# Second weight tile split during the norm phase, second projection group started earlier, and padding-only clears in the channel phase

A Trainium2 kernel in raw Bass, reviewed for correctness before it was run.

## The reference

~~~python
import math
import jax, jax.numpy as jnp
from jax import lax
import numpy as np
D_MODEL = 1024
BATCH = 1
SEQ = 256
DEPTH = 1
DEC_BATCH = 1
DEC_SEQ = 1024
PAST_LEN = 128
A_HEADS = 8
A_HEAD_DIM = 64
A_WIDTH = A_HEADS * A_HEAD_DIM
A_CONV = 5
A_CHUNK = 64
B_GROUPS = ((128, 1), (512, 4), (2048, 16))
B_HEADS_PER_GROUP = 4
B_HEADS = B_HEADS_PER_GROUP * len(B_GROUPS)
B_HEAD_DIM = 64
B_WIDTH = B_HEADS * B_HEAD_DIM
B_OUT_WIDTH = B_HEADS_PER_GROUP * B_HEAD_DIM
B_BLOCK = 64
N_EXPERTS = 16
D_EXPERT = 1024
CAPACITY_FACTOR = 2
EPS = 1e-6
NEG = -1e30
SPLIT_POINTS = (3 * A_WIDTH,
                4 * A_WIDTH,
                4 * A_WIDTH + 2 * A_HEADS,
                4 * A_WIDTH + 4 * A_HEADS,
                4 * A_WIDTH + 4 * A_HEADS + 3 * B_WIDTH)
IN_WIDTH = 4 * A_WIDTH + 4 * A_HEADS + 3 * B_WIDTH + 2 * D_MODEL
kernel_name = "hybrid_deltanet_dilated_attn_ec_moe_encoder"
def rmsnorm(x, g):
    xf = x.astype(jnp.float32)
    y = xf * lax.rsqrt(jnp.mean(xf * xf, axis=-1, keepdims=True) + EPS)
    return (y * g.astype(jnp.float32)).astype(x.dtype)
def l2norm(x):
    xf = x.astype(jnp.float32)
    return xf * lax.rsqrt(jnp.sum(xf * xf, axis=-1, keepdims=True) + EPS)
def alibi_slopes():
    return jnp.asarray(2.0 ** (-8.0 * np.arange(1, B_HEADS + 1) / B_HEADS), dtype=jnp.float32)
def centred_depthwise_conv(x, w):
    c = x.shape[-1]
    pad = (A_CONV - 1) // 2
    return lax.conv_general_dilated(x, w.astype(x.dtype)[:, None, :], window_strides=(1,),
                                    padding=[(pad, pad)], dimension_numbers=('NWC', 'WIO', 'NWC'),
                                    feature_group_count=c)
def gated_delta_chunked(q, k, v, g, beta):
    bn, s, h, dk = q.shape
    dv = v.shape[-1]
    n = s // A_CHUNK
    f32 = jnp.float32
    def to_chunks(t):
        return t.astype(f32).reshape(bn, n, A_CHUNK, h, -1).transpose(1, 0, 3, 2, 4)
    qc = to_chunks(q) * (dk ** -0.5)
    kc, vc = to_chunks(k), to_chunks(v)
    gc = g.astype(f32).reshape(bn, n, A_CHUNK, h).transpose(1, 0, 3, 2)
    bc = beta.astype(f32).reshape(bn, n, A_CHUNK, h).transpose(1, 0, 3, 2)
    gcum = jnp.cumsum(gc, axis=-1)
    idx = jnp.arange(A_CHUNK)
    causal = idx[:, None] >= idx[None, :]
    strict = idx[:, None] > idx[None, :]
    decay = jnp.where(causal, jnp.exp(jnp.minimum(gcum[..., :, None] - gcum[..., None, :], 0.0)), 0.0)
    kb = kc * bc[..., None]
    lower = jnp.where(strict, jnp.einsum('nbhcd,nbhed->nbhce', kb, kc) * decay, 0.0)
    tmat = lower + jnp.eye(A_CHUNK, dtype=f32)
    rhs = jnp.concatenate([vc * bc[..., None], kb * jnp.exp(gcum)[..., None]], axis=-1)
    sol = lax.linalg.triangular_solve(tmat, rhs, left_side=True, lower=True, unit_diagonal=True)
    u, w = sol[..., :dv], sol[..., dv:]
    attn_intra = jnp.where(causal, jnp.einsum('nbhcd,nbhed->nbhce', qc, kc) * decay, 0.0)
    def step(state, inp):
        q_i, k_i, u_i, w_i, a_i, g_i = inp
        v_new = u_i - jnp.einsum('bhcd,bhdv->bhcv', w_i, state)
        o = (jnp.einsum('bhcd,bhdv->bhcv', q_i * jnp.exp(g_i)[..., None], state)
             + jnp.einsum('bhce,bhev->bhcv', a_i, v_new))
        g_last = g_i[..., -1]
        state = (state * jnp.exp(g_last)[..., None, None]
                 + jnp.einsum('bhcd,bhcv->bhdv', k_i * jnp.exp(g_last[..., None] - g_i)[..., None], v_new))
        return state, o
    state0 = jnp.zeros((bn, h, dk, dv), f32)
    _, o = lax.scan(step, state0, (qc, kc, u, w, attn_intra, gcum))
    return o.transpose(1, 0, 3, 2, 4).reshape(bn, s, h, dv)
def dilated_window_attention(q, k, v, window, dilation, slopes):
    bn, s, h, dh = q.shape
    side = window // (2 * dilation)
    length = s // dilation
    nb = -(-length // B_BLOCK)
    lp = nb * B_BLOCK
    bd = bn * dilation
    def to_phases(t):
        t = t.astype(jnp.float32).reshape(bn, length, dilation, h, dh).transpose(0, 2, 1, 3, 4)
        return jnp.pad(t.reshape(bd, length, h, dh), ((0, 0), (0, lp - length), (0, 0), (0, 0)))
    def neighbours(t):
        tb = jnp.pad(t, ((0, 0), (B_BLOCK, B_BLOCK), (0, 0), (0, 0))).reshape(bd, nb + 2, B_BLOCK, h, dh)
        return jnp.concatenate([tb[:, :-2], tb[:, 1:-1], tb[:, 2:]], axis=2)
    qb = to_phases(q).reshape(bd, nb, B_BLOCK, h, dh)
    kb = neighbours(to_phases(k))
    vb = neighbours(to_phases(v))
    qpos = jnp.arange(nb)[:, None] * B_BLOCK + jnp.arange(B_BLOCK)[None, :]
    kpos = (jnp.arange(nb)[:, None] - 1) * B_BLOCK + jnp.arange(3 * B_BLOCK)[None, :]
    delta = kpos[:, None, :] - qpos[:, :, None]
    valid = (jnp.abs(delta) <= side) & (kpos[:, None, :] >= 0) & (kpos[:, None, :] < length)
    dist = (jnp.abs(delta) * dilation).astype(jnp.float32)
    scores = (jnp.einsum('bnqhd,bnkhd->bhnqk', qb, kb) * (dh ** -0.5)
              - slopes[:, None, None, None] * dist)
    scores = jnp.where(valid, scores, NEG)
    lse = jax.nn.logsumexp(scores, axis=-1)
    p = jnp.exp(scores - lse[..., None])
    o = jnp.einsum('bhnqk,bnkhd->bnqhd', p, vb).reshape(bd, lp, h, dh)[:, :length]
    lse = lse.transpose(0, 2, 3, 1).reshape(bd, lp, h)[:, :length]
    o = o.reshape(bn, dilation, length, h, dh).transpose(0, 2, 1, 3, 4).reshape(bn, s, h, dh)
    lse = lse.reshape(bn, dilation, length, h).transpose(0, 2, 1, 3).reshape(bn, s, h)
    return o, lse
def token_mixer(hn, w_in, conv_w, a_log, dt_bias, a_norm, w_proj_a, w_proj_b, w_out):
    bn, s, _ = hn.shape
    dt = hn.dtype
    proj = jnp.einsum('bsd,dc->bsc', hn, w_in)
    qkv_a, z, beta_raw, alpha_raw, qkv_b, gates = jnp.split(proj, SPLIT_POINTS, axis=-1)
    qkv_a = jax.nn.silu(centred_depthwise_conv(qkv_a, conv_w))
    qa, ka, va = [t.reshape(bn, s, A_HEADS, A_HEAD_DIM) for t in jnp.split(qkv_a, 3, axis=-1)]
    qa, ka = l2norm(qa), l2norm(ka)
    beta = jax.nn.sigmoid(beta_raw.astype(jnp.float32)).reshape(bn, s, 2, A_HEADS)
    g = (-jnp.exp(a_log.astype(jnp.float32))
         * jax.nn.softplus(alpha_raw.astype(jnp.float32).reshape(bn, s, 2, A_HEADS) + dt_bias.astype(jnp.float32)))
    o_fwd = gated_delta_chunked(qa, ka, va, g[:, :, 0], beta[:, :, 0])
    flip = lambda t: jnp.flip(t, axis=1)
    o_bwd = flip(gated_delta_chunked(flip(qa), flip(ka), flip(va), flip(g[:, :, 1]), flip(beta[:, :, 1])))
    oa = rmsnorm(o_fwd + o_bwd, a_norm) * jax.nn.silu(z.astype(jnp.float32).reshape(bn, s, A_HEADS, A_HEAD_DIM))
    ya = jnp.einsum('bsc,cd->bsd', oa.reshape(bn, s, A_WIDTH).astype(dt), w_proj_a)
    qb, kb, vb = [t.reshape(bn, s, B_HEADS, B_HEAD_DIM) for t in jnp.split(qkv_b, 3, axis=-1)]
    slopes = alibi_slopes()
    outs, lses = [], []
    for gi, (window, dilation) in enumerate(B_GROUPS):
        hs = slice(gi * B_HEADS_PER_GROUP, (gi + 1) * B_HEADS_PER_GROUP)
        o_g, lse_g = dilated_window_attention(qb[:, :, hs], kb[:, :, hs], vb[:, :, hs], window, dilation, slopes[hs])
        outs.append(o_g)
        lses.append(lse_g)
    weights = jax.nn.softmax(jnp.stack(lses, axis=0), axis=0)
    ob = jnp.sum(weights[..., None] * jnp.stack(outs, axis=0), axis=0)
    yb = jnp.einsum('bsc,cd->bsd', ob.reshape(bn, s, B_OUT_WIDTH).astype(dt), w_proj_b)
    gate_a, gate_b = jnp.split(jax.nn.sigmoid(gates), 2, axis=-1)
    return jnp.einsum('bsd,de->bse', gate_a * ya + gate_b * yb, w_out)
def expert_choice_ffn(hn, w_router, w_gate, w_up, w_down):
    bn, s, d = hn.shape
    t = bn * s
    cap = (CAPACITY_FACTOR * t) // N_EXPERTS
    xt = hn.reshape(t, d)
    aff = jax.nn.softmax(jnp.einsum('td,de->te', xt, w_router).astype(jnp.float32), axis=-1)
    gate, idx = lax.top_k(aff.T, cap)
    xe = xt[idx]
    hdn = jax.nn.silu(jnp.einsum('ecd,edf->ecf', xe, w_gate)) * jnp.einsum('ecd,edf->ecf', xe, w_up)
    ye = jnp.einsum('ecf,efd->ecd', hdn, w_down) * gate[..., None].astype(hn.dtype)
    y = jnp.zeros_like(xt).at[idx.reshape(-1)].add(ye.reshape(-1, d))
    return y.reshape(bn, s, d)
def run_trunk(x, norm_mix, w_in, conv_w, a_log, dt_bias, a_norm, w_proj_a, w_proj_b, w_out,
              norm_ffn, w_router, w_gate, w_up, w_down, norm_final):
    for l in range(DEPTH):
        x = x + token_mixer(rmsnorm(x, norm_mix[l]), w_in[l], conv_w[l], a_log[l], dt_bias[l], a_norm[l],
                            w_proj_a[l], w_proj_b[l], w_out[l])
        x = x + expert_choice_ffn(rmsnorm(x, norm_ffn[l]), w_router[l], w_gate[l], w_up[l], w_down[l])
    return rmsnorm(x, norm_final)
def setup_inputs(seed: int = 0) -> dict:
    key = jax.random.key(seed)
    ks = jax.random.split(key, 20)
    f32 = jnp.float32
    nrm = lambda k, shape, scale: jax.random.normal(k, shape, f32) * scale
    dt0 = jnp.exp(jax.random.uniform(ks[6], (DEPTH, 2, A_HEADS), f32, math.log(1e-3), math.log(1e-1)))
    return {
        "x_prompt": nrm(ks[0], (BATCH, SEQ, D_MODEL), 1.0),
        "x_sample": nrm(ks[1], (DEC_BATCH, DEC_SEQ, D_MODEL), 1.0),
        "norm_mix": 1.0 + nrm(ks[2], (DEPTH, D_MODEL), 0.02),
        "w_in": nrm(ks[3], (DEPTH, D_MODEL, IN_WIDTH), D_MODEL ** -0.5),
        "conv_w": nrm(ks[4], (DEPTH, A_CONV, 3 * A_WIDTH), A_CONV ** -0.5),
        "a_log": jnp.log(jax.random.uniform(ks[5], (DEPTH, 2, A_HEADS), f32, 1.0, 16.0)),
        "dt_bias": dt0 + jnp.log(-jnp.expm1(-dt0)),
        "a_norm": 1.0 + nrm(ks[7], (DEPTH, A_HEAD_DIM), 0.02),
        "w_proj_a": nrm(ks[8], (DEPTH, A_WIDTH, D_MODEL), A_WIDTH ** -0.5),
        "w_proj_b": nrm(ks[9], (DEPTH, B_OUT_WIDTH, D_MODEL), B_OUT_WIDTH ** -0.5),
        "w_out": nrm(ks[10], (DEPTH, D_MODEL, D_MODEL), D_MODEL ** -0.5),
        "norm_ffn": 1.0 + nrm(ks[11], (DEPTH, D_MODEL), 0.02),
        "w_router": nrm(ks[12], (DEPTH, D_MODEL, N_EXPERTS), D_MODEL ** -0.5),
        "w_gate": nrm(ks[13], (DEPTH, N_EXPERTS, D_MODEL, D_EXPERT), D_MODEL ** -0.5),
        "w_up": nrm(ks[14], (DEPTH, N_EXPERTS, D_MODEL, D_EXPERT), D_MODEL ** -0.5),
        "w_down": nrm(ks[15], (DEPTH, N_EXPERTS, D_EXPERT, D_MODEL), D_EXPERT ** -0.5),
        "norm_final": 1.0 + nrm(ks[16], (D_MODEL,), 0.02),
    }
def reference(x_prompt, x_sample, norm_mix, w_in, conv_w, a_log, dt_bias, a_norm, w_proj_a, w_proj_b,
              w_out, norm_ffn, w_router, w_gate, w_up, w_down, norm_final):
    y_prompt = run_trunk(x_prompt, norm_mix, w_in, conv_w, a_log, dt_bias, a_norm, w_proj_a, w_proj_b, w_out,
                         norm_ffn, w_router, w_gate, w_up, w_down, norm_final)
    y_sample = run_trunk(x_sample, norm_mix, w_in, conv_w, a_log, dt_bias, a_norm, w_proj_a, w_proj_b, w_out,
                         norm_ffn, w_router, w_gate, w_up, w_down, norm_final)
    return (y_prompt, y_sample)
_drawn_inputs = setup_inputs
def setup_inputs(seed=0):
    import zlib
    import numpy as np
    out = dict(_drawn_inputs(seed))
    spreads = {}
    factors = {'norm_mix': 2.969, 'a_norm': 4.656, 'norm_ffn': 3.375, 'norm_final': 2.861}
    for name, (base, spread) in spreads.items():
        noise = np.random.default_rng([zlib.crc32(name.encode()), seed]).standard_normal(out[name].shape)
        drawn = base * np.exp(spread * noise) if base else spread * noise
        out[name] = __import__('jax').numpy.asarray(drawn.astype(out[name].dtype))
    for name, factor in factors.items():
        out[name] = (out[name] * factor).astype(out[name].dtype)
    return out
~~~

## The kernel before

This version passed the check below.

Parts that the change does not touch are left out, as marked.

~~~python
from contextlib import ExitStack, contextmanager
from dataclasses import dataclass
import numpy as np
import concourse.bass as bass
from concourse import mybir
ALU = mybir.AluOpType
ACT = mybir.ActivationFunctionType
F32 = mybir.dt.float32
U32 = mybir.dt.uint32
AX = mybir.AxisListType
P = 128
D = 1024
KT = D // P
TS, TP = 1024, 256
T = TS + TP
NT = T // P
CHUNKS = ((0, 512), (512, 512), (1024, 256))
CONV = 5
RAW = T + 6
EPS = 1e-6
A_TILES = 12
TOK_COLS = 3360
TOK_BLOCK = 336
TOK_BLOCKS = TOK_COLS // TOK_BLOCK
@contextmanager
def signals(nc):
    held = []
    def signal(name):
        held.append(nc.alloc_semaphore(name))
# ... lines 30 to 33 left out
HEADS, HD = 8, 64
CH = 64
STEPS = T // CH
S_STEPS = TS // CH
# ... lines 38 to 45 left out
F32R = mybir.dt.float32r
def rest(dve, out, whole, rounded):
    return dve.tensor_tensor(out, whole, rounded.bitcast(F32), ALU.subtract)
def multiply_split(pe, out, stationary, moving, first, last):
    pairs = ((0, 0), (0, 1), (1, 0))
# ... lines 51 to 54 left out
class ChannelWeights:
    whole: object
    rounded: object
    rest: object
    loaded: list
    rounded_done: object
    split_done: object
    wide: object
    proj_done: object
LN_AND_EXP = "natural_log_exp_and_others"
CHUNK_TILES = 4
def channel_weights(nc, ctx):
    sb = lambda n, d: ctx.enter_context(nc.sbuf_tensor(n, [P, 2, KT, P], d))
    sem = nc.alloc_semaphore
    return ChannelWeights(sb("ch_w", F32), sb("ch_w_rounded", F32R), sb("ch_w_rest", F32R), [sem(f"ch_w_ready{b}") for b in range(2)], sem("ch_w_rounded"), sem("ch_w_split"),
                          ctx.enter_context(nc.psum_tensor("ch_wide", [P, 2, 2, 512], F32)), sem("ch_proj_done"))
def project_rows(pe, out, weights, b, moving, ks):
    for k in ks:
        mm = multiply_split(pe, out, (weights.rounded[:, b, k, :], weights.rest[:, b, k, :]), (moving[0][:, k], moving[1][:, k]), k == 0, k == KT - 1)
    return mm
def phase_norm(nc, io, nT, nT_lo, ident, weights, spare):
    with ExitStack() as ctx:
        sb = lambda n, s, d=F32: ctx.enter_context(nc.sbuf_tensor(n, s, d))
        ps = lambda n, s: ctx.enter_context(nc.psum_tensor(n, s, F32))
        sem = ctx.enter_context(signals(nc))
        SPARE_TILES = 3
# ... lines 81 to 89 left out
        GROUPED = [(0,), (1,), *((t, t + 1) for t in range(2, NT, 2))]
# ... lines 91 to 100 left out
        xt_done = sem("p1_xt")
        rounded = sem("p1_rounded")
        rest_done = sem("p1_rest_done")
        with nc.Block() as block:
            @block.sync
            def _(sp):
                def load_weights(c):
                    sp.dma_start(weights.whole[:, c], io["w_ch"][c]).then_inc(weights.loaded[c], 16)
                for t in range(NT):
                    sp.dma_start(x_tile(t), io["x"][t * P:(t + 1) * P]).then_inc(x_in[t], 16)
                    if t == 0:
                        sp.dma_start(gain[:], io["norm_mix"].partition_broadcast(P)).then_inc(const_in, 16)
                        sp.dma_start(ident[:], io["ident"]).then_inc(const_in, 16)
                    if t == 2:
                        load_weights(0)
                load_weights(1)
            @block.gpsimd
            def _(pool):
                pool.memset(root_in[:], 1.0).then_inc(root_ready, 1)
            @block.scalar
            def _(act):
                def square(t):
                    act.wait_ge(x_in[t], 16)
                    if t:
                        act.wait_ge(sumsq, t)
                    act.activation(sq[:], x_tile(t), ACT.Square, accum_out=ss[:, 0, t:t + 1]).then_inc(sumsq, 1)
# ... lines 127 to 129 left out
                def round_tile(t):
                    for h in range(2):
                        act.wait_ge(xt_done, 2 * t + h + 1)
                        act.copy(nT[:, 4 * h:4 * h + 4, bass.ds(t * P, P)], px[:, t % 2, h, :].rearrange("p (k t) -> p k t", k=4)).then_inc(rounded, 1)
                act.wait_ge(root_ready, 1)
                act.activation(root_in[:], root_in[:], ACT.Sqrt).then_inc(root_loaded, 1)
# ... lines 136 to 138 left out
                root(1)
                for t in range(2, NT):
                    square(t)
                    if t >= 3:
                        round_tile(t - 3)
                        if t % 2 == 1:
                            root(group_of[t])
                    if t == 4:
                        act.wait_ge(weights.loaded[0], 16)
                        act.copy(weights.rounded[:, 0], weights.whole[:, 0]).then_inc(weights.rounded_done, 1)
                for t in range(NT - 3, NT):
                    round_tile(t)
                act.wait_ge(root_loaded, 1)
            @block.vector
            def _(dve):
                def inverse(g):
                    dve.wait_ge(sumsq, GROUPED[g][-1] + 1)
                    dve.tensor_scalar(ss[:, 1, group(g)], ss[:, 0, group(g)], 1.0 / D, EPS, ALU.mult, ALU.add).then_inc(mean_done, 1)
                    dve.wait_ge(mean_done, g + 1)
                    dve.reciprocal(ss[:, 1, group(g)], ss[:, 1, group(g)]).then_inc(inv_done, 1)
                def normalise(t):
                    dve.wait_ge(rstd_done, group_of[t] + 1)
                    if t >= 2:
                        dve.wait_ge(xt_done, 2 * (t - 2) + 2)
                    dve.scalar_tensor_tensor(out=xn[:, t % 2, :], in0=x_tile(t), scalar=ss[:, 2, t:t + 1], in1=gain[:], op0=ALU.mult, op1=ALU.mult).then_inc(xn_done, 1)
                def split(t):
                    for h in range(2):
                        here = lambda a: a[:, 4 * h:4 * h + 4, bass.ds(t * P, P)]
                        dve.wait_ge(rounded, 2 * t + h + 1)
                        rest(dve, here(nT_lo), px[:, t % 2, h, :].rearrange("p (k t) -> p k t", k=4), here(nT)).then_inc(rest_done, 1)
                inverse(0)
                dve.wait_ge(const_in, 32)
                normalise(0)
                inverse(1)
                normalise(1)
                for t in range(NT):
                    if t % 2 == 0 and t + 2 < NT:
                        inverse(group_of[t + 2])
                    split(t)
                    if t + 2 < NT:
                        normalise(t + 2)
                    if t == 2:
                        dve.wait_ge(weights.rounded_done, 1)
                        rest(dve, weights.rest[:, 0], weights.whole[:, 0], weights.rounded[:, 0]).then_inc(weights.split_done, 1)
            @block.tensor
            def _(pe):
                def first_rows(j, ks):
                    cols = slice(512 * j, 512 * j + 512)
                    mm = project_rows(pe, weights.wide[:, 0, j], weights, 0, (nT[:, :, cols], nT_lo[:, :, cols]), ks)
                    if ks[-1] == KT - 1:
                        mm.then_inc(weights.proj_done, 1)
                pe.wait_ge(const_in, 32)
                for t in range(NT):
                    pe.wait_ge(xn_done, t + 1)
                    for h in range(2):
                        if t >= 2:
                            pe.wait_ge(rest_done, 2 * t + h - 3)
                        for k in range(4):
                            mm = pe.transpose(px[:, t % 2, h, k * P:(k + 1) * P], xn[:, t % 2, (4 * h + k) * P:(4 * h + k + 1) * P], ident[:])
                        mm.then_inc(xt_done, 1)
                    if t == CHUNK_TILES:
                        pe.wait_ge(weights.split_done, 1)
                        pe.wait_ge(rest_done, 2 * CHUNK_TILES)
                    if CHUNK_TILES <= t < 2 * CHUNK_TILES:
                        first_rows(0, range(2 * (t - CHUNK_TILES), 2 * (t - CHUNK_TILES) + 2))
                pe.wait_ge(rest_done, 4 * CHUNK_TILES)
                first_rows(1, range(KT))
CH_TILES = 24
GAP = T + 2
PAD = 64
QK_COLS = PAD + TS + PAD + TP + PAD
GROUPS = (1, 4, 16)
def phase_channels(nc, io, dr, nT, nT_lo, ident, weights, tokens):
    with ExitStack() as ctx:
        sb = lambda n, s, d=F32: ctx.enter_context(nc.sbuf_tensor(n, s, d))
        ps = lambda n, s: ctx.enter_context(nc.psum_tensor(n, s, F32))
        sem = ctx.enter_context(signals(nc))
        wbuf, w_hi, w_lo = weights.whole, weights.rounded, weights.rest
        taps = sb("ch_taps", [P, A_TILES, CONV])
        power = sb("ch_power", [P, A_TILES])
        headsum = sb("ch_headsum", [P, P])
        raw = sb("ch_raw", [P, 2, RAW])
        conv = sb("ch_conv", [P, GAP])
        act_out = sb("ch_act", [P, 2, GAP])
        sq = sb("ch_sq", [P, GAP])
        rn = sb("ch_rn", [P, GAP])
        kn = sb("ch_kn", [P, 2, GAP])
        tok = sb("ch_tok", [P, 2, NT, P])
        perm = tokens.stage.rearrange("p t c -> p (t c)")[:, 0:2 * QK_COLS].rearrange("p (b c) -> p b c", b=2)
        eps = sb("ch_eps", [P, 1])
        wide = weights.wide
        tail = ps("ch_tail", [P, 512])
        aux = ps("ch_aux", [P, 3, 512])
        w_ready, w_rounded, w_split = weights.loaded, weights.rounded_done, weights.split_done
        const_ready = sem("ch_const_ready")
        pads_ready = sem("ch_pads_ready")
        proj_done = weights.proj_done
        raw_done = sem("ch_raw_done")
        conv_step = sem("ch_conv_step")
# ... lines 238 to 248 left out
        KN_STORES = 4
        def region(b, j):
            return wide[:, b, j, :] if j < 2 else tail[:, 0:CHUNKS[2][1]]
        with nc.Block() as block:
            @block.sync
            def _(sp):
# ... lines 255 to 268 left out
                with sp.Fori(1, A_TILES // 2 + 1) as i:
                    for b in range(2):
                        load(2 * i + b, b)
                        store(2 * i + b - 2, b)
                with sp.Fori(A_TILES // 2 + 1, CH_TILES // 2) as i:
                    for b in range(2):
                        load(2 * i + b, b)
                sp.dma_start(tokens.whole[:], io["w_tok"][0]).then_inc(tokens.loaded, 16)
                for b in range(2):
                    sp.wait_ge(kn_out[b], KN_STORES * 16 * A_TILES // 2)
            @block.gpsimd
            def _(pool):
                pool.memset(raw[:], 0.0).then_inc(pads_ready, 1)
                pool.memset(rn[:], 0.0).then_inc(pads_ready, 1)
                pool.memset(eps[:], EPS).then_inc(pads_ready, 1)
                pool.memset(perm[:], 0.0).then_inc(pads_ready, 1)
                def store(c, b, i):
                    pool.wait_ge(tok_done, 3 * c + 3)
                    pool.dma_start(dr["qkv_tok"][:, bass.ds(c * P, P)].rearrange("(t p) c -> p t c", p=P), tok[:, b]).then_inc(tok_out[b], 16)
                walk(pool, A_TILES, 0, store)
                def store_permuted(c, b):
                    pool.wait_ge(raw_done, 3 * c + 3)
                    pool.dma_start(dr["qk_att"][bass.ds((c - A_TILES) * P, P), :], perm[:, b]).then_inc(perm_out[b], 16)
                with pool.Fori(A_TILES // 2, CH_TILES // 2 - 1) as i:
                    for b in range(2):
                        store_permuted(2 * i + b, b)
                store_permuted(CH_TILES - 2, 0)
                rows = dr["qk_att"][(CH_TILES - 1 - A_TILES) * P:]
                for done, cols in ((2, slice(0, PAD + TS)), (3, slice(PAD + TS, QK_COLS))):
                    pool.wait_ge(raw_done, 3 * (CH_TILES - 1) + done)
                    pool.dma_start(rows[:, cols], perm[:, 1, cols]).then_inc(tokens.rows_stored, 16)
                for b in range(2):
                    pool.wait_ge(tok_out[b], 16 * A_TILES // 2)
                    pool.wait_ge(perm_out[b], 16 * ((CH_TILES - A_TILES) // 2 - b))
            @block.tensor
            def _(pe):
                def project(c, b, i, j):
# ... lines 306 to 311 left out
                    at, n = CHUNKS[j]
                    project_rows(pe, region(b, j)[:, 0:n], weights, b, (nT[:, :, at:at + n], nT_lo[:, :, at:at + n]), range(KT)).then_inc(proj_done, 1)
                def to_tokens(c, b):
                    pe.wait_ge(kn_done, c + 1)
# ... lines 316 to 342 left out
                tile(1, 1, 0)
                walk(pe, A_TILES, 2, lambda c, b, i: None if isinstance(c, int) else tile(c, b, i))
                tile(A_TILES, 0, A_TILES // 2)
                tile(A_TILES + 1, 1, A_TILES // 2)
                with pe.Fori(A_TILES // 2 + 1, CH_TILES // 2) as i:
                    for b in range(2):
                        for j in range(3):
                            project(2 * i + b, b, i, j)
                pe.wait_ge(tok_done, 3 * A_TILES)
                keep_busy(pe, aux[:, 0, 0:P], ident, 12)
            @block.scalar
            def _(act):
                act.wait_ge(pads_ready, 4)
                act.wait_ge(const_ready, 48)
                def evacuate(c, b, j):
                    act.wait_ge(proj_done, 3 * c + j + 1)
                    if j == 0 and not early(c, 2):
                        act.wait_ge(conv_step, CONV * (c - 1))
                    at, n = CHUNKS[j]
                    at += 2 + (2 if j == 2 else 0)
                    act.copy(raw[:, b, at:at + n], region(b, j)[:, 0:n]).then_inc(raw_done, 1)
                def tokens_out(c, b, i):
                    if not early(c, 2):
                        act.wait_ge(tok_out[b], 16 * i)
                    for j, (lo, hi) in enumerate(((0, 4), (4, 8), (8, NT))):
                        act.wait_ge(tr_done, 3 * c + j + 1)
                        act.copy(tok[:, b, lo:hi, :], aux[:, j, 0:(hi - lo) * P].rearrange("p (t c) -> p t c", c=P)).then_inc(tok_done, 1)
                def inverse_norm(c):
                    act.preload_act_table_set(LN_AND_EXP)
                    act.wait_ge(ss_done, c + 1)
                    if not early(c, 1):
                        act.wait_ge(kn_done, c)
                    act.activation(rn[:, 0:TS], aux[:, 0:2, :], ACT.Ln, bias=eps[:]).then_inc(ln_done, 1)
                    act.activation(rn[:, TS + 2:], aux[:, 2, 0:TP], ACT.Ln, bias=eps[:]).then_inc(ln_done, 1)
                    act.wait_ge(ln_done, 2 * c + 2)
                    act.activation(rn[:], rn[:], ACT.Exp, scale=power[:, bass.ds(c, 1)]).then_inc(rn_done, 1)
                def silu(c, b):
                    act.wait_ge(conv_step, CONV * (c + 1))
# ... lines 381 to 398 left out
                def permute(c, b, dilation, j):
# ... lines 400 to 403 left out
                    length = (TS if j < 2 else TP) // dilation
                    base = PAD if j < 2 else 2 * PAD + TS
                    first = at // dilation if j < 2 else 0
                    out = perm[:, b, base:base + length * dilation].rearrange("p (f t) -> p f t", f=dilation)[:, :, first:first + n // dilation]
                    act.copy(out, region(b, j)[:, 0:n].rearrange("p (t f) -> p f t", f=dilation)).then_inc(raw_done, 1)
                c = A_TILES
                for j in range(3):
# ... lines 411 to 425 left out
            def _(dve):
                def split(c, b, i):
                    dve.wait_ge(w_ready[b], 16 * (i + 1))
                    if not early(c, 2):
                        dve.wait_ge(proj_done, 3 * c - 3)
                    dve.tensor_copy(w_hi[:, b], wbuf[:, b]).then_inc(w_rounded, 1)
                    dve.wait_ge(w_rounded, c + 1)
                    rest(dve, w_lo[:, b], wbuf[:, b], w_hi[:, b]).then_inc(w_split, 1)
                def normalise(c, b, i):
                    dve.wait_ge(rn_done, c + 1)
                    if not early(c, 2):
                        dve.wait_ge(tr_done, 3 * c - 3)
                        dve.wait_ge(kn_out[b], KN_STORES * 16 * i)
                    dve.tensor_tensor(kn[:, b], act_out[:, b], rn[:], ALU.mult).then_inc(kn_done, 1)
                def convolve(c, b, taps_now):
                    if taps_now[0] == 0:
# ... lines 442 to 444 left out
                    for j in taps_now:
                        tap = taps[:, bass.ds(c, 1), j:j + 1].rearrange("p a b -> p (a b)")
                        if j == 0:
                            dve.tensor_scalar(conv[:], raw[:, b, 0:GAP], tap, None, ALU.mult).then_inc(conv_step, 1)
                        else:
                            dve.wait_ge(conv_step, CONV * c + j)
                            dve.scalar_tensor_tensor(out=conv[:], in0=raw[:, b, j:j + GAP], scalar=tap, in1=conv[:],
                                                     op0=ALU.mult, op1=ALU.add).then_inc(conv_step, 1)
                def tile(c, b, i):
                    if not early(c, 1):
                        split(c + 1, 1 - b, i + b)
                    convolve(c, b, range(2))
                    if not early(c, 1):
                        normalise(c - 1, 1 - b, i - (1 - b))
                    convolve(c, b, range(2, CONV))
                split(1, 1, 0)
                dve.wait_ge(const_ready, 48)
                walk(dve, A_TILES, 4, tile)
                split(A_TILES + 1, 1, A_TILES // 2)
                normalise(A_TILES - 1, 1, A_TILES // 2 - 1)
                with dve.Fori(A_TILES // 2 + 1, CH_TILES // 2) as i:
                    for b in range(2):
                        split(2 * i + b, b, i)
                dve.wait_ge(tokens.loaded, 16)
                dve.tensor_copy(tokens.rounded[:], tokens.whole[:]).then_inc(tokens.rounded_done, 1)
                dve.wait_ge(tokens.rounded_done, 1)
                rest(dve, tokens.rest[:], tokens.whole[:], tokens.rounded[:]).then_inc(tokens.split_done, 1)
GH = 4
WIN = 2 * P
OUT_W = GH * HD + 2 * GH
V_ROWS = QK_COLS
UNIT_HEADS = [2 * (s % 2) + s // 2 for s in range(GH)]
LOADED_AHEAD = 3
UNITS = 3 * NT
MIXER_AT = (4, 5, 6)
BEGUN_AT = (7, 8)
ORDER = (*range(TS // P, NT), *range(TS // P))
V_RING = 5
V_BLOCKS = NT + 2
# ... lines 484 to 493 left out
def phase_attention(nc, io, dr, ident, spare, begun, load_mixer_first):
    with ExitStack() as ctx:
        sb = lambda n, s, d=F32: ctx.enter_context(nc.sbuf_tensor(n, s, d))
        ps = lambda n, s: ctx.enter_context(nc.psum_tensor(n, s, F32))
# ... lines 498 to 546 left out
        FIRST_TABLES = [bias_of(ORDER[0], g) for g in range(3)]
        OTHER_TABLES = []
# ... lines 549 to 552 left out
        with nc.Block() as block:
            @block.sync
            def _(sp):
                rows = dr["qk_att"].rearrange("(s g p) c -> p s g c", s=2, p=P)
                vrows = dr["v_att"].rearrange("g r c -> r g c")
                def load(t):
                    b, tile = t % LOADED_AHEAD, ORDER[t]
                    if t >= LOADED_AHEAD:
                        sp.wait_ge(weighed, 3 * (t - LOADED_AHEAD + 1))
                    q0 = P * tile + PAD + (PAD if tile >= TS // P else 0)
                    for g in range(3):
                        if t == 0:
                            n = FIRST_TABLES[g]
                            sp.dma_start(distance[:, n], io["att_distance"][n]).then_inc(distance_loaded[n], 16)
                        sp.dma_start(q[:, b, g], rows[:, 0, 2 * g:2 * g + 2, q0:q0 + P]).then_inc(qk_loaded[b][g], 16)
                        sp.dma_start(k[:, b, g], rows[:, 1, 2 * g:2 * g + 2, q0 - PAD:q0 - PAD + WIN]).then_inc(qk_loaded[b][g], 16)
                    for h, m in enumerate(v_blocks(t)):
                        if t == 0 or m > v_blocks(t - 1)[1]:
                            sp.dma_start(v[:, m % V_RING], vrows[q0 - PAD + h * P:q0 - PAD + h * P + P]).then_inc(v_loaded[m % V_RING], 16)
                def load_tables(t):
                    for n in OTHER_TABLES:
# ... lines 574 to 616 left out
            def _(pe):
# ... lines 618 to 636 left out
                def weigh(u):
# ... lines 638 to 647 left out
                    for slot, h in enumerate(UNIT_HEADS):
                        for half in range(2):
                            for queries in (slice(0, PAD), slice(PAD, P)):
                                mm = pe.matmul(values[queries, u % 2, h * HD:(h + 1) * HD], pt[:, u % 2, half, slot, queries], v[:, blocks[half] % V_RING, g, h * HD:(h + 1) * HD],
                                               start=(half == 0), stop=(half == 1))
# ... lines 653 to 665 left out
            def _(act):
                def rows_out(u):
                    t, g = u // 3, u % 3
                    act.wait_ge(weighed, u + 1)
                    act.copy(stage[:, t % LOADED_AHEAD, g, 0:GH * HD], values[:, u % 2, 0:GH * HD]).then_inc(row_done, 1)
                def turned_out(u):
                    act.wait_ge(turned_done, u + 1)
                    if u >= 2:
                        act.wait_ge(weighed, u - 1)
                    act.copy(pt[:, u % 2, 0], turned[:, 0]).then_inc(pt_act, 1)
                def exponentials(u):
                    t, g = u // 3, u % 3
# ... lines 678 to 731 left out
BIASES = 8
PICKED = ((0, 0), (1, 0), (TS // P - 1, 0), (0, 1), (1, 1), (0, 2), (TS // P, 1), (TS // P, 2))
SLOPES = [float(x) for x in (2.0 ** (-8.0 * np.arange(1, 13) / 12)).astype(np.float32)]
def slope_of(n, slot):
    return SLOPES[PICKED[n][1] * GH + UNIT_HEADS[slot]]
def attention_distances():
    qi = np.arange(P)[:, None]
    delta = np.arange(WIN)[None, :] - PAD - qi
    out = []
    for t, g in PICKED:
# ... lines 742 to 749 left out
BLK = 32
FAR = (slice(0, BLK), slice(P - BLK, P))
NEAR = (slice(BLK, 2 * BLK), slice(2 * BLK, 3 * BLK))
NH = HEADS
# ... lines 754 to 757 left out
BETA_AT, ALPHA_AT, V_AT, Z_AT, GATE_AT = 0, 16, 32, 800, 1312
COLS = 5 * HEADS
GROUP_COUNT = TOK_BLOCKS * NT
VALUES_BEFORE = 3
def step_at(s):
    return 21 + 15 * s // 4
class TokenWeights:
    def __init__(self, nc, ctx):
        sb = lambda n, s, d=F32: ctx.enter_context(nc.sbuf_tensor(n, s, d))
        self.whole = sb("tk_w", [P, KT, TOK_BLOCK])
        self.rounded = sb("tk_w_rounded_first", [P, KT, TOK_BLOCK], F32R)
        self.rest = sb("tk_w_rest_first", [P, KT, TOK_BLOCK], F32R)
        self.stage = sb("tk_stage_second", [P, NT, TOK_BLOCK])
        self.loaded = nc.alloc_semaphore("tk_w_ready")
        self.rounded_done = nc.alloc_semaphore("tk_w_first_rounded")
        self.split_done = nc.alloc_semaphore("tk_w_first_split")
        self.rows_stored = nc.alloc_semaphore("ch_rows_stored")
def phase_tokens(nc, io, dr, nT, nT_lo, ident, tokens):
    with ExitStack() as ctx:
        sb = lambda n, s, d=F32: ctx.enter_context(nc.sbuf_tensor(n, s, d))
        ps = lambda n, s: ctx.enter_context(nc.psum_tensor(n, s, F32))
        sem = ctx.enter_context(signals(nc))
        BANKS = 4
        PARTS = 4
        wbuf, w_ready = tokens.whole, tokens.loaded
        w_hi = (tokens.rounded, sb("tk_w_rounded", [P, KT, TOK_BLOCK], F32R))
        w_lo = (tokens.rest, sb("tk_w_rest", [P, KT, TOK_BLOCK], F32R))
# ... lines 785 to 791 left out
        DCOLS_AT = 4 * NT * 2 * HEADS
        PACKED_AT = DCOLS_AT + NT * 2 * COLS
        TRI_AT = PACKED_AT + NT * 32
# ... lines 795 to 848 left out
        LAQ_STORES = 5
        SLOTS_N = range(GROUP_COUNT + 4)
        part_of = lambda part: slice(part * KT // PARTS, (part + 1) * KT // PARTS)
        with nc.Block() as block:
# ... lines 853 to 930 left out
            def _(pool):
                pool.memset(zero, 0.0).then_inc(zeroed, 1)
                pool.wait_ge(zeroed, 1)
                for r in (0, PAD + TS, 2 * PAD + TS + TP):
                    pool.dma_start(dr["v_att"][:, r:r + PAD, :].rearrange("g p c -> p g c"), zero).then_inc(pads_built, 16)
                def build_values():
                    pool.wait_ge(stored[0], 32)
# ... lines 938 to 1018 left out
            def _(act):
                def copy_out(n):
# ... lines 1021 to 1026 left out
                    if t == 0 and c == 2:
                        act.wait_ge(v_step, 3)
                    act.copy(stage[c % 2][:, t, :], acc[:, n % BANKS, 0:TOK_BLOCK]).then_inc(copied[0], 1)
                def growth(s):
                    b = s % 2
# ... lines 1032 to 1078 left out
            def _(dve):
                def split(c, part):
                    ks = part_of(part)
                    if part == 0:
# ... lines 1083 to 1086 left out
                    dve.wait_ge(w_rounded, PARTS * (c - 1) + part + 1)
                    rest(dve, w_lo[c % 2][:, ks], wbuf[:, ks], w_hi[c % 2][:, ks]).then_inc(w_split, 1)
                def copy_out(n):
                    c, t = n // NT, n % NT
# ... lines 1091 to 1190 left out
BATCH = 4
TOKEN_BATCHES = 3
BATCH_STRIDE = 5
LATE_GROUPS = STEPS // BATCH - TOKEN_BATCHES
BLOCK = BLK * BLK
TERMS = (BLK // 2) * (BLK // 2)
PART_ROWS = (0, 8, 15, 22, BLK - 1)
# ... lines 1198 to 1250 left out
RING = 4
# ... lines 1252 to 1259 left out
LOADED_EARLY = 2
LOADS = 10
DELTA_SHAPES = dict(at=[P, NH, CH], kq=[P, NH, 2 * CH], off=[P, NH, BLK], x0=[P, NH, BLK], x1=[P, NH, BLK], kv=[P, 2, NH, HD])
# ... lines 1263 to 1282 left out
class EarlyLoads:
# ... lines 1284 to 1293 left out
    CONSTANTS = 16 * 4
# ... lines 1295 to 1304 left out
def early_loads(nc, ctx):
    sb = lambda n, shape: ctx.enter_context(nc.sbuf_tensor(n, shape, F32))
# ... lines 1307 to 1309 left out
    return EarlyLoads(**of, cols=cols, spread=spread, const_in=nc.alloc_semaphore("dl_const_in"), loaded=[nc.alloc_semaphore(f"dl_loaded{b}") for b in range(LOADED_EARLY)])
AHEAD_STEPS = RING - 1
MIXER_STEPS = (4, 7, 10, 13)
FIRST_TILE_STEP = STEPS - 3
def phase_delta(nc, io, dr, ident, begun, load_mixer, first_tile):
    with ExitStack() as ctx:
        sb = lambda n, s, d=F32: ctx.enter_context(nc.sbuf_tensor(n, s, d))
        ps = lambda n, s: ctx.enter_context(nc.psum_tensor(n, s, F32))
# ... lines 1318 to 1345 left out
        with nc.Block() as block:
# ... lines 1347 to 1493 left out
            def _(act):
                def step(s, b, i, prompt):
                    act.wait_ge(v_done, s + 1)
                    act.copy(paired(vb[:]), vbank).then_inc(v_out, 1)
                    if isinstance(s, int) and s == STEPS - 2:
                        first_tile.activate(act)
# ... lines 1500 to 1502 left out
                    for d in range(2):
                        half = slice(HD * (1 - d), HD * (1 - d) + HD)
                        act.copy(ostage[half, b % 2], uobank[half, b % 2, d]).then_inc(o_out, 1)
                    act.wait_ge(o_out, 2 * s + 2)
                    if not (isinstance(s, int) and s + AHEAD_STEPS >= STEPS):
# ... lines 1508 to 1569 left out
EXPERTS = 16
CAP_S, CAP_P = 2 * TS // EXPERTS, 2 * TP // EXPERTS
SLOTS = CAP_S + CAP_P
HALF = 512
MIXER_WEIGHTS = len(MIXER_AT) + len(MIXER_STEPS)
def shared_weights(nc, ctx, io):
    held = ctx.enter_context(nc.sbuf_tensor("weights", [P, HELD, KT, PIECE], F32))
    wide = [held[:, n:n + 2].rearrange("p s k c -> p (s k c)").rearrange("p (k c) -> p k c", c=D) for n in range(0, HELD, 2)]
    mixer = wide[0], wide[1][:, 0:2], wide[2:]
    mixer_ready = nc.alloc_semaphore("mixer_weights_ready")
    mixer_rest_ready = nc.alloc_semaphore("mixer_rest_ready")
    w_loaded = [nc.alloc_semaphore(f"expert_weights_{n}_loaded") for n in range(HELD)]
# ... lines 1582 to 1593 left out
GANG = 4
GANGS = EXPERTS // GANG
QUARTERS = P // CAP_P
QUARTER = D // QUARTERS
class FirstTile:
    def __init__(self, nc, ctx, held):
        sb = lambda n, s: ctx.enter_context(nc.sbuf_tensor(n, s, F32))
# ... lines 1601 to 1614 left out
        self.loaded, self.eps_set, self.summed, self.squared, self.mean, self.dm, self.silu, self.ln, self.rstd, self.exp, self.gate_done, self.on_done, self.weighted_done = (
            nc.alloc_semaphore(f"ft_{n}") for n in names)
    LOADS = 6
# ... lines 1618 to 1682 left out
LAST = 5
ROUNDS = CAP_S // 8
PROMPT_ROUNDS = CAP_P // 8
LOW_TILES = 5
LOW_W, HIGH_W = LOW_TILES * P, TS - LOW_TILES * P
ROWS_H, ROWS_P = slice(0, EXPERTS), slice(32, 32 + EXPERTS)
LOW_AT_ONCE = {9: (0, 0, 1, 2), 10: (1, 1, 2, 3)}
LAST_SAMPLE = TS // P - 1
class Routing:
    def __init__(self, nc, ctx):
        sb = lambda n, s, d=F32: ctx.enter_context(nc.sbuf_tensor(n, s, d))
# ... lines 1694 to 1698 left out
def phase_merge(nc, io, dr, ident, weights, weights_ready, rest_ready, load_rest, load_ahead, first_tile, routing):
    with ExitStack() as ctx:
        sb = lambda n, s, d=F32: ctx.enter_context(nc.sbuf_tensor(n, s, d))
        ps = lambda n, s: ctx.enter_context(nc.psum_tensor(n, s, F32))
# ... lines 1703 to 1749 left out
        S = {n: sem(f"mg_{n}") for n in (
# ... lines 1751 to 1760 left out
        with nc.Block() as block:
# ... lines 1762 to 1965 left out
            def _(act):
# ... lines 1967 to 1972 left out
                def mix_out(t):
                    act.wait_ge(S["mix_turned"], t + 1)
                    act.copy(mixes_t(t)[:], wide_turned[:]).then_inc(S["mix_t"], 1)
                def open_gates(t):
                    act.wait_ge(gates_in[t % 3], 16 * (t // 3 + 1))
                    act.activation(gates[:, t % 3], gates[:, t % 3], ACT.Sigmoid).then_inc(S["sig"], 1)
                def turned_out(t):
                    act.wait_ge(S["on_turned"], t + 1)
                    if t >= 2:
                        act.wait_ge(S["y_done"], 4 * (t - 1))
                    act.copy(mixin_t[:, t % 2], in_turned[:, 0:6, :]).then_inc(S["on_t"], 1)
                last_sample = NT + 2
                turned_out(0)
                first_tile.open_gates(act)
                for c in range(1, NT + LAST):
# ... lines 1988 to 2019 left out
                    if has(c - 4):
                        act.wait_ge(S["hn_turned"], c - 3)
                        act.copy(hn_t[:], wide_turned[:]).then_inc(S["hn_t"], 1)
                    if c == last_sample - 1:
                        exponentials(c - 4)
# ... lines 2025 to 2234 left out
MERGE_STEPS = 6
BUSY_NORMED, BUSY_COPY, BUSY_TURNED, BUSY_RANKS, BUSY_GATHER, BUSY_ROUNDED = 16, 4, 4, 16, 12, 8
DE = 1024
FT = DE // P
PIECE = 2 * P
NP = 3 * KT // 2
WIDE = 1024
HALVES = 2
HALF_TILES = FT // HALVES
HELD = 8
SPLIT = 5
AHEAD = 3
PLACES = 10
LAST_E = EXPERTS - 1
FINAL_SLOTS = NT // 2
FINAL_FIRST = 2
FINAL_SQUARES = {6: (0, 1), 7: (2, 3), 10: (4, 5), 11: (6, 7, 8, 9)}
def phase_experts(nc, io, dr, ident, held, w_loaded, routing, y):
    with ExitStack() as ctx:
        sb = lambda n, s, d=F32: ctx.enter_context(nc.sbuf_tensor(n, s, d))
        ps = lambda n, s: ctx.enter_context(nc.psum_tensor(n, s, F32))
# ... lines 2256 to 2307 left out
        H = NT // FINAL_SLOTS
        def opens(e):
            return e % GANG == GANG - 1 and e + 1 < EXPERTS
        with nc.Block() as block:
# ... lines 2312 to 2465 left out
            def _(act):
                def round_weights(i):
# ... lines 2468 to 2470 left out
                    if i >= SPLIT:
                        act.wait_ge(s_done, i - SPLIT + 1)
                    act.copy(w_hi[:, i % SPLIT], raw(i)).then_inc(w_rounded, 1)
                def round_x(e):
                    act.wait_ge(x_turned, e + 1)
                    act.copy(xt[:, :, 0], flat(x_turned_to).rearrange("p (k n) -> p k n", k=KT)).then_inc(xt_hi, 1)
                def take_prompt(g):
                    act.wait_ge(xp_turned, g + 1)
                    act.copy(xpt[:, g % 2, 0:4], y_acc[:, 0].rearrange("p (k n) -> p k n", k=4)).then_inc(xpt_low, 1)
                def silu(e, f):
                    act.wait_ge(s_done, at(e, HALF_TILES * (f + 1)))
# ... lines 2482 to 2487 left out
                def round_hidden(e, f):
                    act.wait_ge(h_turned, 2 * e + f + 1)
                    act.copy(ht[:, 4 * f:4 * f + 4, 0], turned_to(f)[:, 0:512].rearrange("p (k n) -> p k n", k=4)).then_inc(ht_hi, 1)
                    act.wait_ge(hp_turned, 2 * e + f + 1)
                    act.copy(hpt[:, 4 * f:4 * f + 4], turned_to(f)[:, 512:512 + P].rearrange("p (k n) -> p k n", k=4)).then_inc(hpt_out, 1)
                def rows_out(e):
                    act.wait_ge(s_done, at(e, NP))
# ... lines 2495 to 2548 left out
            def _(dve):
                def split_weights(i):
                    if i >= NP * EXPERTS:
                        return
                    dve.wait_ge(w_rounded, i + 1)
                    rest(dve, w_lo[:, i % SPLIT], raw(i), w_hi[:, i % SPLIT]).then_inc(w_split, 1)
                def rest_x(e):
                    dve.wait_ge(xt_hi, e + 1)
                    rest(dve, xt[:, :, 1], flat(x_turned_to).rearrange("p (k n) -> p k n", k=KT), xt[:, :, 0]).then_inc(xt_lo, 1)
                def take_prompt(g):
                    dve.wait_ge(xp_turned, g + 1)
# ... lines 2560 to 2569 left out
                def rest_hidden(e, f):
                    dve.wait_ge(ht_hi, 2 * e + f + 1)
                    rest(dve, ht[:, 4 * f:4 * f + 4, 1], turned_to(f)[:, 0:512].rearrange("p (k n) -> p k n", k=4), ht[:, 4 * f:4 * f + 4, 0]).then_inc(ht_lo, 1)
                def final_inverse(k):
                    cols = slice(H * k, H * k + H)
# ... lines 2575 to 2630 left out
def layer(nc, io, y):
    dram = lambda n, s, d=F32: nc.dram_tensor(n, s, d, kind="Internal").ap()
# ... lines 2633 to 2640 left out
    with nc.sbuf_tensor("identity", [P, P], F32) as ident:
        with nc.sbuf_tensor("normed", [P, KT, T], F32R) as normed, nc.sbuf_tensor("normed_rest", [P, KT, T], F32R) as normed_lo:
# ... lines 2643 to 2692 left out
def kernel(**inputs):
# ... lines 2694 to 2697 left out
    io = {n[3:]: nc.dram_tensor(n, a.shape, mybir.dt.from_np(a.dtype), kind="ExternalInput").ap() for n, a in arrays.items()}
    y = nc.dram_tensor("y", [T, D], F32, kind="ExternalOutput").ap()
# ... lines 2700 to 2703 left out
~~~

## The change

The change shortens the hand-over from the norm phase to the channel phase. The scalar and vector engines now round and split channel weight tile 1 at the end of `phase_norm`, so the vector engine no longer does it at the start of `phase_channels`. The tensor engine runs the first three k-slices of the second 512-column projection before the last tile's transposes, filling a wait. The gpsimd engine clears only the padding columns of `raw`, `rn` and `perm`, because every other column is written before it is read.

~~~diff
--- before.py
+++ after.py
@@ -110,9 +110,9 @@
                     sp.dma_start(x_tile(t), io["x"][t * P:(t + 1) * P]).then_inc(x_in[t], 16)
                     if t == 0:
                         sp.dma_start(gain[:], io["norm_mix"].partition_broadcast(P)).then_inc(const_in, 16)
                         sp.dma_start(ident[:], io["ident"]).then_inc(const_in, 16)
-                    if t == 2:
+                    if t == 3:
                         load_weights(0)
                 load_weights(1)
             @block.gpsimd
             def _(pool):
@@ -147,8 +147,10 @@
                         act.wait_ge(weights.loaded[0], 16)
                         act.copy(weights.rounded[:, 0], weights.whole[:, 0]).then_inc(weights.rounded_done, 1)
                 for t in range(NT - 3, NT):
                     round_tile(t)
+                act.wait_ge(weights.loaded[1], 16)
+                act.copy(weights.rounded[:, 1], weights.whole[:, 1]).then_inc(weights.rounded_done, 1)
                 act.wait_ge(root_loaded, 1)
             @block.vector
             def _(dve):
                 def inverse(g):
@@ -179,17 +181,23 @@
                         normalise(t + 2)
                     if t == 2:
                         dve.wait_ge(weights.rounded_done, 1)
                         rest(dve, weights.rest[:, 0], weights.whole[:, 0], weights.rounded[:, 0]).then_inc(weights.split_done, 1)
+                dve.wait_ge(weights.rounded_done, 2)
+                rest(dve, weights.rest[:, 1], weights.whole[:, 1], weights.rounded[:, 1]).then_inc(weights.split_done, 1)
             @block.tensor
             def _(pe):
                 def first_rows(j, ks):
                     cols = slice(512 * j, 512 * j + 512)
                     mm = project_rows(pe, weights.wide[:, 0, j], weights, 0, (nT[:, :, cols], nT_lo[:, :, cols]), ks)
                     if ks[-1] == KT - 1:
                         mm.then_inc(weights.proj_done, 1)
                 pe.wait_ge(const_in, 32)
+                AHEAD = 3
                 for t in range(NT):
+                    if t == NT - 1:
+                        pe.wait_ge(rest_done, 4 * CHUNK_TILES)
+                        first_rows(1, range(AHEAD))
                     pe.wait_ge(xn_done, t + 1)
                     for h in range(2):
                         if t >= 2:
                             pe.wait_ge(rest_done, 2 * t + h - 3)
@@ -200,10 +208,9 @@
                         pe.wait_ge(weights.split_done, 1)
                         pe.wait_ge(rest_done, 2 * CHUNK_TILES)
                     if CHUNK_TILES <= t < 2 * CHUNK_TILES:
                         first_rows(0, range(2 * (t - CHUNK_TILES), 2 * (t - CHUNK_TILES) + 2))
-                pe.wait_ge(rest_done, 4 * CHUNK_TILES)
-                first_rows(1, range(KT))
+                first_rows(1, range(AHEAD, KT))
 CH_TILES = 24
 GAP = T + 2
 PAD = 64
 QK_COLS = PAD + TS + PAD + TP + PAD
@@ -277,12 +284,14 @@
                 for b in range(2):
                     sp.wait_ge(kn_out[b], KN_STORES * 16 * A_TILES // 2)
             @block.gpsimd
             def _(pool):
-                pool.memset(raw[:], 0.0).then_inc(pads_ready, 1)
-                pool.memset(rn[:], 0.0).then_inc(pads_ready, 1)
+                for at in (0, TS + 2, RAW - 2):
+                    pool.memset(raw[:, :, at:at + 2], 0.0).then_inc(pads_ready, 1)
                 pool.memset(eps[:], EPS).then_inc(pads_ready, 1)
-                pool.memset(perm[:], 0.0).then_inc(pads_ready, 1)
+                pool.memset(rn[:, TS:TS + 2], 0.0).then_inc(pads_ready, 1)
+                for at in (0, PAD + TS, QK_COLS - PAD):
+                    pool.memset(perm[:, :, at:at + PAD], 0.0).then_inc(pads_ready, 1)
                 def store(c, b, i):
                     pool.wait_ge(tok_done, 3 * c + 3)
                     pool.dma_start(dr["qkv_tok"][:, bass.ds(c * P, P)].rearrange("(t p) c -> p t c", p=P), tok[:, b]).then_inc(tok_out[b], 16)
                 walk(pool, A_TILES, 0, store)
@@ -351,9 +360,9 @@
                 pe.wait_ge(tok_done, 3 * A_TILES)
                 keep_busy(pe, aux[:, 0, 0:P], ident, 12)
             @block.scalar
             def _(act):
-                act.wait_ge(pads_ready, 4)
+                act.wait_ge(pads_ready, 8)
                 act.wait_ge(const_ready, 48)
                 def evacuate(c, b, j):
                     act.wait_ge(proj_done, 3 * c + j + 1)
                     if j == 0 and not early(c, 2):
@@ -456,9 +465,8 @@
                     convolve(c, b, range(2))
                     if not early(c, 1):
                         normalise(c - 1, 1 - b, i - (1 - b))
                     convolve(c, b, range(2, CONV))
-                split(1, 1, 0)
                 dve.wait_ge(const_ready, 48)
                 walk(dve, A_TILES, 4, tile)
                 split(A_TILES + 1, 1, A_TILES // 2)
                 normalise(A_TILES - 1, 1, A_TILES // 2 - 1)
~~~

## The check

The check is the build for the chip, then a run in the instruction-level simulator with its race detector on. The run must end, and the outputs must be finite and agree with the reference within bounds. The ways it can end:

A. it passes
B. a data race: two accesses to the same memory (SBUF, PSUM or DRAM) that nothing orders, a PSUM bank conflict among them
C. a semaphore race: a wait that different increments can meet, or an increment or clear that is not ordered with a wait and can change what the wait sees
D. deadlock or hang: instructions wait on each other for ever, whether the build finds the cycle, the simulator stops, or the run times out
E. NaN or inf turns up in an output or on the way
F. wrong values: finite, but they differ from the reference by more than the check allows
G. a read of memory that was never written or still holds another tile's data, or an access out of bounds
H. the build refuses the kernel: no space, an operand or instruction that the hardware rules do not allow, or a check of the builder such as low-precision accumulation
I. the chip stops the program with an error

## The review, before the run

**Padding clears (largest change in behaviour).** The simulator fills unwritten memory with NaN, so every column must still get a writer.
- `raw` has RAW = 1286 columns. `evacuate` writes 2–513, 514–1025 and, with the extra 2, 1028–1283. The memsets cover 0–1, 1026–1027 and 1284–1285, for both `b`. The union is complete, and `raw[:, b, j:j + GAP]` with j up to 4 ends at 1286.
- `rn` has GAP = 1282 columns. The two Ln calls write 0–1023 and 1026–1281, and the memset covers 1024–1025. The whole-row Exp therefore reads only written data. The gap columns start from 0 as before.
- `perm` has QK_COLS = 1472 columns. `permute` fills 64–1087 and 1152–1407. The pads at 0, 1088 and 1408, 64 columns each, complete the row before it is stored.
- `pads_ready` gets 3 + 1 + 1 + 3 = 8 increments, and the wait is `act.wait_ge(pads_ready, 8)`. The vector engine's reads and the pool's stores follow through ACT's `raw_done`, as they did before. A stale, smaller wait in the omitted lines is the only way this could break, and none is visible.

**Weight tile 1 in `phase_norm`.** `load_weights(1)` has no semaphore wait in front of it on SP, so `act.wait_ge(weights.loaded[1], 16)` is met.
- ACT's copy raises `rounded_done` to 2. The vector engine waits for 2, subtracts, and raises `split_done` to 2.
- `split(1, 1, 0)` is removed, so each counter still gets exactly one increment for c = 1. `tile` skips the split of c + 1 when c is 0, so nothing splits tile 1 twice.
- `split(2)` then waits `w_rounded` ≥ 3, which is two from ACT and one from its own copy.
- `split(3)` waits `w_ready[1]` ≥ 32 and `proj_done` ≥ 6 before it replaces `w_hi[:, 1]`.
- A reload of `whole[:, 1]` that follows the split also follows ACT's read, because the subtraction waited for the copy.
- The ACT copy into F32R is the same operation already used for tile 0, so the numerics do not change.

**Earlier projection group.** Before t = 9 the tensor engine waits `rest_done` ≥ 16, which is both halves of tiles 0–7. `first_rows(1, ...)` reads columns 512–1023, tiles 4–7, so both `nT` and `nT_lo` are ready. Tile 0's weights were awaited at t = 4.

Possible cycle: `rest_done` 16 needs `split(7)`, which needs `round_tile(7)`, which needs `xt_done` 16 from the transposes at t = 7. None of these needs the tensor engine's t = 9. The vector engine runs `split(7)` before `normalise(9)`, so the tensor engine already depended on it through `xn_done` 10. There is no deadlock.

**Accumulation group.** Slices 0–2 open it with `k == 0`. Slices 3–7 continue it and close at k = 7. Only the second call has `ks[-1] == KT - 1`, so `proj_done` still reaches 2.

The interleaved transposes write `px`, while the group lives in `weights.wide[:, 0, 1]`, a different 2 KiB bank. The Trainium skill's PSUM page says a first matmul clears written bits only in its own bank and quadrants, so the partial sum survives. `first_rows(0, ...)` was already interleaved with transposes in the same way.

**Moved load of tile 0.** It is now queued after x tile 3. ACT waits for it at t = 4, after `square(4)`, which needs an x tile queued behind it anyway. No SP wait is involved.

**Shapes and names.** The local `AHEAD = 3` shadows a module constant of the same value inside one function. The memset views are plain slices of views already sliced elsewhere.

**Least trust:** the coverage and count of the padding clears, because omitted code in `phase_channels` also touches these buffers. The arithmetic closes in everything shown.

Chances: A 91%, B 2%, C 2%, D 1%, E 1%, F 1%, G 1%, H 1%, I 0%.

Forecast: A.

## The result

The version passed the check. It also gave the right result on a Trainium2 chip.

## An earlier try

An earlier version of this change read memory that it had not written, or went out of bounds:

~~~text
RuntimeError: Attempt to read data for sbuf tensor ch_raw (id: 25) accessed memory that's potentially conflicting with
  - xall (line 77, 
~~~

From that version to this one:

~~~diff
--- before.py
+++ after.py
@@ -279,19 +279,19 @@
                         store(2 * i + b - 2, b)
                 with sp.Fori(A_TILES // 2 + 1, CH_TILES // 2) as i:
                     for b in range(2):
                         load(2 * i + b, b)
                 sp.dma_start(tokens.whole[:], io["w_tok"][0]).then_inc(tokens.loaded, 16)
                 for b in range(2):
                     sp.wait_ge(kn_out[b], KN_STORES * 16 * A_TILES // 2)
             @block.gpsimd
             def _(pool):
-                for at in (0, TS + 2):
+                for at in (0, TS + 2, RAW - 2):
                     pool.memset(raw[:, :, at:at + 2], 0.0).then_inc(pads_ready, 1)
                 pool.memset(eps[:], EPS).then_inc(pads_ready, 1)
                 pool.memset(rn[:, TS:TS + 2], 0.0).then_inc(pads_ready, 1)
                 for at in (0, PAD + TS, QK_COLS - PAD):
                     pool.memset(perm[:, :, at:at + PAD], 0.0).then_inc(pads_ready, 1)
                 def store(c, b, i):
                     pool.wait_ge(tok_done, 3 * c + 3)
                     pool.dma_start(dr["qkv_tok"][:, bass.ds(c * P, P)].rearrange("(t p) c -> p t c", p=P), tok[:, b]).then_inc(tok_out[b], 16)
                 walk(pool, A_TILES, 0, store)
@@ -355,19 +355,19 @@
                 tile(A_TILES + 1, 1, A_TILES // 2)
                 with pe.Fori(A_TILES // 2 + 1, CH_TILES // 2) as i:
                     for b in range(2):
                         for j in range(3):
                             project(2 * i + b, b, i, j)
                 pe.wait_ge(tok_done, 3 * A_TILES)
                 keep_busy(pe, aux[:, 0, 0:P], ident, 12)
             @block.scalar
             def _(act):
-                act.wait_ge(pads_ready, 7)
+                act.wait_ge(pads_ready, 8)
                 act.wait_ge(const_ready, 48)
                 def evacuate(c, b, j):
                     act.wait_ge(proj_done, 3 * c + j + 1)
                     if j == 0 and not early(c, 2):
                         act.wait_ge(conv_step, CONV * (c - 1))
                     at, n = CHUNKS[j]
                     at += 2 + (2 if j == 2 else 0)
                     act.copy(raw[:, b, at:at + n], region(b, j)[:, 0:n]).then_inc(raw_done, 1)
                 def tokens_out(c, b, i):
~~~

## Which parts matter

Each of these was run through the same check:

- the change without its part at lines 151 to 151 (from `act.wait_ge(root_loaded, 1)`) of the kernel before: deadlocked ("DeadlockException: Deadlock detected! / simulate(): machine quiescent with 6 timeline(s) still parked — deadlock: /   core 0 I-255: parked on SemWait { wait: SyncWait { sync_type: semaphore, id: 106, ant_name: Some("ch_w_rounded"), wait_mode: sem_ge_imm, wait_value: Some(2), wait_reg: None }, receive_overhead_ns: 7 }")
- the change without its part at lines 281 to 284 (from `pool.memset(raw[:], 0.0).then_inc(pads_ready, 1)`) of the kernel before: deadlocked ("DeadlockException: Deadlock detected! / simulate(): machine quiescent with 45 timeline(s) still parked — deadlock: /   core 0 I-1347: parked on SemWait { wait: SyncWait { sync_type: semaphore, id: 110, ant_name: Some("ch_pads_ready"), wait_mode: sem_ge_imm, wait_value: Some(8), wait_reg: None }, receive_overhead_ns: 4 }")

## Why

**Padding columns of `raw`.** The earlier try decides this place. It cleared `raw` only at 0 and `TS + 2`, and the simulator refused a read of `ch_raw`, whose bytes were still in conflict with `xall`, a tensor named with line 77.

The columns show the gap. `raw` has 1286 columns, and `evacuate` writes 2–513, 514–1025 and 1028–1283. The two memsets gave 0–1 and 1026–1027, so 1284–1285 had no writer.

`convolve` reads `raw[:, b, j:j + GAP]` with GAP = 1282. Tap 3 ends at column 1284 and tap 4 at column 1285, so both need the tail. The memset at `RAW - 2` supplies exactly those two columns. The old `pool.memset(raw[:], 0.0)` had covered them without anyone having to count.

**Padding of `rn` and `perm`.** The same count closes here.
- The two `Ln` calls write `rn` 0–1023 and 1026–1281, and the memset adds 1024–1025 before `Exp` reads the whole row.
- `permute` writes 64–1087 and 1152–1407 of 1472 columns. The three 64-column memsets fill the rest before `perm[:, b]` is stored.

Dropping one of these memsets was not run.

**Count on `pads_ready`.** The memsets raise it 3 + 1 + 1 + 3 = 8 times, and ACT waits for 8. The earlier try had seven of each, and both sides moved together.

With the old gpsimd block restored there are only four increments. That run deadlocked with a wait for 8 on `ch_pads_ready`. It proves the coupling of count and wait, and says nothing about coverage. A wait smaller than 8 would no longer hold ACT behind the last clears; that was not run.

**Weight tile 1.** In `phase_norm`, ACT now copies tile 1 after its last `round_tile` and raises `rounded_done` to 2. The vector engine waits with `dve.wait_ge(weights.rounded_done, 2)` after its last tile and then subtracts.

Without the ACT part, that run deadlocked with a wait for 2 on `ch_w_rounded`. The only increment left in `phase_norm` is tile 0's. The next one stands in `split` of `phase_channels`, later in the vector engine's own program, behind the wait that needs it.

Removing `split(1, 1, 0)` keeps one increment per tile, so `dve.wait_ge(w_rounded, c + 1)` still matches for c = 2 and after. Keeping that call as well was not run.

**Early start of the second projection.** Before the transposes of t = 9, the tensor engine waits for `rest_done` 16, which is both halves of tiles 0–7. The projection reads columns 512–1023, which are tiles 4–7.

There is no cycle. `split(7)` needs the transposes of t = 7, which stand earlier in the tensor engine's order. The vector engine runs `split(7)` before `normalise(9)`, which t = 9 awaits anyway.

The group opens at k = 0 and stays open while transposes write `px`, a separate PSUM tensor. `ks[-1] == KT - 1` holds only in the second call, so `proj_done` rises once for it. A smaller `rest_done` wait, or a second increment, was not run.

**What the evidence leaves open.** The moved `load_weights(0)` and the early projection have no run of their own. They are covered by the pass of the whole version, by its right result on the chip, and by reading the code. No timing is shown, so any gain in speed is unsettled.

## On a chip

A simulator pass leaves real engine timing open. The Trainium skill's PSUM page says that two engines on one bank and quadrant at the same time raise an error on the chip; the check counts such a bank conflict under B and reported none. The result shown says that this version also gave the right values on a Trainium2 chip. Whether every timing on the chip is as kind, nothing shown settles.

## The review in hindsight

The forecast was right. The deciding step was the column union for `raw`: the memsets cover "0–1, 1026–1027 and 1284–1285", and the read with j up to 4 "ends at 1286". That is precisely the place where the earlier try failed. The runs also bear out the count of 8 `pads_ready` increments against the wait, and the need for ACT's copy that raises `rounded_done` to 2.

One small gap lies in the stated risk. The review gave as its reason "The simulator fills unwritten memory with NaN", which is right for bytes never written, but it did not name bytes that still belong to an earlier tensor. The earlier try stopped instead on a refused read, because those bytes conflicted with `xall` from an earlier phase. The coverage argument is the same, but the missed columns of `raw` fell under G rather than E.

## What to carry to other kernels

When a whole-buffer clear is cut down to its padding, list every writer's column range and every read, and check that the union covers each column that is read, gaps and last column included; in the earlier try the two tail columns, read only by the last taps, were missed. Bytes without a new writer may still belong to an earlier phase's tensor, and the simulator then refuses the read. When one clear becomes several, recount the increments and the wait together: four increments against a wait for 8 hung. When work moves to an earlier phase, move the increment along with the wait that counts on it, as the deadlock on `ch_w_rounded` shows.
